# A change to a kernel

A Trainium2 kernel in raw Bass. Each change is traced through the code before it is run; then its result is given, and at the end why.

## The inputs

From the reference program:

~~~python
D_MODEL = 2048
BATCH = 1
SEQ = 256
DEPTH = 2
MIX = D_MODEL
D_MLA = MIX // 2
D_CONV = MIX - D_MLA
N_HEADS = 8
NOPE_DIM = 128
ROPE_DIM = 64
V_DIM = D_MLA // N_HEADS
QK_DIM = NOPE_DIM + ROPE_DIM
Q_LORA = 512
KV_LORA = 256
ROPE_THETA = 10000.0
Q_BLOCK = 128
CONV_K = 31
IN_COLS = Q_LORA + KV_LORA + ROPE_DIM + D_MLA + 2 * D_CONV + D_CONV
EPS = 1e-6
DEPTH_2 = 1
GRID_W = 64
D_MIX = D_MODEL
NH_A = 4
DH_A = D_MIX // 2 // NH_A
W_A = NH_A * DH_A
NH_B = 8
DH_B = (D_MIX - W_A) // NH_B
W_B = NH_B * DH_B
CHUNK = 64
WIN_ROWS_MAX = 8
WIN_COLS = 16
D_FF = ((8 * D_MODEL // 3 + 255) // 256) * 256
CONV_W = 3
N_MOD = 6
N_GATES = 4 * NH_A
IN_SIZES = (W_A, W_A, W_A, W_A, N_GATES, W_B, W_B, W_B)
IN_COLS_2 = sum(IN_SIZES)
IN_SPLITS = tuple(int(s) for s in np.cumsum(IN_SIZES)[:-1])
_drawn_inputs = setup_inputs
def setup_inputs(seed=0):
    out = dict(first_inputs(seed))
    for name, value in second_inputs(seed + 1).items():
        if name != "x":
            out[name + "_2"] = value
    return out
def setup_inputs(seed=0):
    import zlib
    import numpy as np
    out = dict(_drawn_inputs(seed))
    spreads = {}
    factors = {'ada_b': 2.794,
     'q_lat_g': 8.0,
     'kv_lat_g': 3.987,
     'q_norm_g': 8.0,
     'k_norm_g': 8.0,
     'glu_b': 8.0,
     'dw_b': 5.653,
     'conv_ln_g': 3.042,
     'conv_ln_b': 8.0,
     'b_pw': 5.612,
     'g_norm1_2': 8.0,
     'g_head_a_2': 45.2,
     'rpb_2': 8.0,
     'g_norm2_2': 8.0,
     'conv_b_2': 23.698,
     'g_final_2': 8.595}
    for name, (base, spread) in spreads.items():
        noise = np.random.default_rng([zlib.crc32(name.encode()), seed]).standard_normal(out[name].shape)
        drawn = base * np.exp(spread * noise) if base else spread * noise
        out[name] = __import__('jax').numpy.asarray(drawn.astype(out[name].dtype))
    for name, factor in factors.items():
        out[name] = (out[name] * factor).astype(out[name].dtype)
    return out
~~~

## The kernel

This version passes the check below. Parts that the changes do not touch are left out, as marked.

~~~python
from contextlib import ExitStack
import math
import concourse.bass as bass
from concourse import mybir
F32 = mybir.dt.float32
F32R = mybir.dt.float32r
I32 = mybir.dt.int32
ALU = mybir.AluOpType
ACT = mybir.ActivationFunctionType
AX_X = mybir.AxisListType.X
P = 128
T = 256
TT = T // P
DM = 2048
KT = DM // P
LAYERS = 2
NH = 8
NOPE, ROPE, QLORA, KVLORA = 128, 64, 512, 256
QK = NOPE + ROPE
HALF = ROPE // 2
DC = 1024
CT = DC // P
TAPS = 31
# ... lines 24 to 26 left out
GRID = 64
ROWS = T // GRID
# ... lines 29 to 31 left out
CB = 256
UK = 4
UNIT = UK * CB
RAW, PARTS = 8, 4
GROUP = 2048
AC = 1024
AU = KT * GROUP // AC
ASLOTS = 4
FSLOTS = 8
PAD = 2 * GRID - 1
HEADS_AHEAD = 4
MLSTM_FIRST = 3
MEAN_STEPS = (2, 8, 13)
LAST_MEAN_STEP = 1
VAR_STEP = 3
# ... lines 47 to 54 stand in the diff
ROPE_THETA = 10000.0
ROUND = 1.5 * 2.0 ** 23
PI_IN = 3.1415925
TWO_PI = (6.28125, 1.93500518798828125e-3, 3.01991598195675e-7)
class Product:
    def __init__(self, name, weights, blocks, cols, units, body, kind, hi, lo, col, ada=None, early=False):
        self.name, self.weights, self.blocks, self.cols = name, weights, blocks, cols
        self.native, self.unsplit = lo is None, 0
        self.units, self.body, self.kind, self.hi, self.lo = units, body, kind, hi, lo
        self.col, self.ada = col, ada
        self.early = early
        self.u0 = self.b0 = 0
    def unit(self, i, k, u):
        per = self.body * len(self.units)
        fixed = self.u0 + k * len(self.units) + u
        return i * per + fixed, fixed
def program(nc, a, out):
    ctx = ExitStack()
    base = -(-nc.sbuf_base // 32) * 32
    with ctx:
        def at(name, kb, shape, dt=F32):
            return nc.alloc_sbuf_tensor_at(name, shape, dt, offset=base + int(kb * 1024))
        def sem(name):
            return ctx.enter_context(nc.semaphore(name))
# ... lines 79 to 84 left out
        h_hi = at("h_hi", 80, [P, KT, T], F32R)
        h_lo = at("h_lo", 96, [P, KT, T], F32R)
# ... lines 87 to 95 left out
        par = at("par", 113, [P, 564])
        mod = at("mod", 115.25, [P, 12, KT])
# ... lines 98 to 101 left out
        c_act = at("c_act", 118 + 224 / 1024, [P, 2, KT])
# ... lines 103 to 110 left out
        ada_raw = at("ada_raw", W0, [P, ASLOTS, AC])
        ada_first = at("ada_first", 96, [P, FSLOTS - ASLOTS, AC])
        ada_acc = at("ada_acc", W0 + 16, [P, GROUP])
# ... lines 114 to 120 left out
        krope = at("krope", W0 + 31.5, [P, TT, ROPE])
# ... lines 122 to 131 left out
        UW = TAPS - 1 + T
        u_pad = at("u_pad", W1 + 16, [P, CT, UW])
# ... lines 134 to 147 left out
        sig = at("sig", W2 + 24, [P, 2, T])
# ... lines 149 to 155 left out
        kbT = at("kbT", B1 + 16, [P, NH, T])
        vb_tok = at("vb_tok", B1 + 24, [P, TT, DC])
        bias = at("bias", B1 + 32, [P, 2, NH, ROWS, GRID])
# ... lines 159 to 162 left out
        kaT = at("kaT", B1 + 24, [P, CT, T])
        va_tok = at("va_tok", B1 + 32, [P, TT, DC])
        ada_acc9 = at("ada_acc9", B1 + 48, [P, GROUP])
        oaT = at("oaT", B1 + 40, [P, CT, T])
# ... lines 167 to 196 left out
        g_free = [sem("g_free0"), sem("g_free1")]
        ada_loaded = [sem(f"ada_loaded{s}") for s in range(FSLOTS)]
        w_hi_done = sem("w_hi_done")
        w_split = sem("w_split")
# ... lines 201 to 206 stand in the diff
        ident_zero = sem("ident_zero")
        ident_done = sem("ident_done")
        ones_done = sem("ones_done")
        mask_done = sem("mask_done")
        silu_done = sem("silu_done")
        stat_ready = sem("stat_ready")
# ... lines 213 to 219 left out
        gap_summed = sem("gap_summed")
# ... lines 221 to 242 left out
        o_read = sem("o_read")
# ... lines 244 to 250 left out
        bias_masked = sem("bias_masked")
# ... lines 252 to 271 left out
        full = [(k, UK) for k in range(0, KT, UK)]
        prods = []
        def product(*args, **kw):
            g = Product(*args, **kw)
            if prods:
                g.u0 = prods[-1].u0 + prods[-1].blocks * len(prods[-1].units)
                g.b0 = prods[-1].b0 + prods[-1].blocks
                g.unsplit = prods[-1].unsplit + prods[-1].native * prods[-1].blocks * len(prods[-1].units)
            prods.append(g)
            return g
        def plain(start):
            return lambda i, k, B: start + (i * B + k) * CB
        O_ROPE, O_GATE = QLORA + KVLORA, QLORA + KVLORA + ROPE
        O_U, O_CG = O_GATE + DC, O_GATE + 3 * DC
        G = {}
        for l in range(LAYERS):
# ... lines 288 to 297 stand in the diff
            G["q", l] = product("q", a["w_q_up"][l], 4, 2 * QK, [(0, 2), (2, 2)], 4, "b",
                                lat[:, 0:4, :], None, lambda i, k, B: (i * B + k) * 2 * QK,
                                ada=(3 + 3 * l, 16, 1))
            G["pw", l] = product("pw", a["w_pw"][l], 4, CB, full[0:2], 4, "a", conv, None, plain(0),
                                 ada=(3 + 3 * l, 24, 1))
            G["outca", l] = product("outca", a["w_out"][l, DC:2 * DC], 4, CB, full[0:2], 4, "a", cgate, None, plain(0),
                                    ada=(4 + 3 * l, 0, 2))
            G["outcb", l] = product("outcb", a["w_out"][l, DC:2 * DC], 4, CB, full[0:2], 4, "a", cgate, None, plain(DM // 2),
                                    ada=(4 + 3 * l, 16, 2))
            G["outm", l] = product("outm", a["w_out"][l, 0:DC], 8, CB, full[0:2], 4, "a", m_hi, m_lo, plain(0))
        w2 = a["w_in_2"][0]
# ... lines 309 to 320 stand in the diff
        G["out2a"] = product("out2a", a["w_out_2"][0, 0:DC], 8, CB, full[0:2], 4, "a", hA_hi, hA_lo,
                             plain(0))
        G["upa"] = product("upa", a["w_up_2"][0], 2 * UP_FIRST, CB, full, 2, "a", h_hi, h_lo,
                           lambda i, k, B: i * CB + (1 - k) * DFF, ada=(11, 0, 0.5), early=True)
        G["upb"] = product("upb", a["w_up_2"][0], FT - 2 * UP_FIRST, CB, full, 2, "a", h_hi, h_lo,
                           lambda i, k, B: UP_FIRST * CB + i * CB + (1 - k) * DFF, early=True)
        G["down"] = product("down", a["w_down_2"][0], 8, CB,
                            [(k * FT // 12, (k + 1) * FT // 12 - k * FT // 12) for k in range(12)], 2, "a", G_hi, G_lo,
                            plain(0))
        after = {id(g): n for g, n in zip(prods, prods[1:] + [None])}
        PA, PB, PC = 236, 348, 476
# ... lines 332 to 338 left out
        for l in range(LAYERS):
            uses += ([f"norm{l}"] if l else []) + [f"mod{2 + 3 * l}", f"lat_q{l}", f"lat_kv{l}", f"mean{l}", f"var{l}",
# ... lines 341 to 344 left out
        USE = {n: i for i, n in enumerate(uses)}
        def stat_write(pe, use):
            if USE[use]:
                pe.wait_ge(stat_read, USE[use])
        def stat_wait(e, use):
            e.wait_ge(stat_ready, USE[use] + 1)
        X_TR, PAR_TR, KR_TR, QK_TR, Y_TR = 0, 8, [11, 28], [12, 29], 45
# ... lines 352 to 361 left out
        def acc_of(n):
            return {1: ada_acc1, 9: ada_acc9}.get(n, ada_acc)
# ... lines 364 to 397 left out
        def wait_loaded(e, g, i, k, u):
            per, fixed = g.body * len(g.units), g.unit(0, k, u)[1]
            e.wait_ge(w_loaded[fixed % RAW], i * (16 * per // RAW) + 16 * (fixed // RAW + 1))
        def wait_full(e, g, i, k):
            e.wait_ge(w_used, g.unit(i, k, len(g.units) - 1)[0] + 1)
        def wait_out(e, g):
            for p in range(2):
                e.wait_ge(g_free[p], 2 * ((g.b0 + g.blocks + 1 - p) // 2))
        def half(g, k, q):
            if g.kind == "s":
                return banks_g[(g.b0 + k) % 2][0][0:g.cols, 0:T]
            cols = T if g.kind == "a" else g.cols
            return banks_g[(g.b0 + k) % 2][q][:, 0:cols]
        def freed(ins, g, k):
            ins.then_inc(g_free[(g.b0 + k) % 2], 1)
        def wait_read(e, g, i, k, q):
            e.wait_ge(g_free[(g.b0 + k) % 2], i * g.body + (2 * ((g.b0 + k) // 2) + q + 1))
        def tile_of(t, i, k, q, B, first=0):
            return t[:, bass.ds(i * (2 * B) + (2 * k + q + first), 1), :].rearrange("p a b -> p (a b)")
# ... lines 417 to 424 left out
        def ada_pieces(before, u, units):
            if before is None or before[0].ada is None:
                return []
            g, i, k = before
            n, j0, each = g.ada
            per = int(g.body * len(g.units) * each)
            fixed = [j0 + f for v in units_beside(before, u, units) for f in range(math.ceil(v * each), math.ceil((v + 1) * each))]
            return [(n, i * per + f, i * (per // 2) + f // 2, f, i * (per // ASLOTS) + ((AU * (n - 2) + f) // ASLOTS + 2 * AU // FSLOTS + 1))
                    for f in fixed]
        block = ctx.enter_context(nc.Block())
        @block.sync
        def _(sp):
            def ada_load_first(n, j):
                w, grp, _ = groups[n]
                slot, c0 = (AU * n + j) % FSLOTS, grp * GROUP + j % 2 * AC
                src = w.rearrange("(p m) n -> p m n", m=KT)[:, j // 2:j // 2 + 1, c0:c0 + AC]
                sp.dma_start(first_slot(slot), src).then_inc(ada_loaded[slot], 16)
            def ada_load(n, m, fixed):
                w, grp, _ = groups[n]
                slot, c0 = fixed % ASLOTS, grp * GROUP + fixed % 2 * AC
                src = w.rearrange("(p m) n -> p m n", m=KT)[:, bass.ds(m, 1), c0:c0 + AC]
                sp.dma_start((ada_late if n == 11 else ada_raw)[:, slot:slot + 1, :], src).then_inc(ada_loaded[slot], 16)
            def load(g, i, k, before=None, _=None, __=None):
                if g is G["upa"] and before[0] is not g:
                    sp.wait_ge(hA_ready, NHA)
                for u, (k0, nk) in enumerate(g.units):
                    n, fixed = g.unit(i, k, u)
# ... lines 452 to 455 left out
                    dst = w_raw[:, fixed % RAW, 0:nk * g.cols].rearrange("p (k n) -> p k n", k=nk)
                    sp.dma_start(dst, src).then_inc(w_loaded[fixed % RAW], 16)
                    for m, j, row, f, _ in ada_pieces(before, u, len(g.units)):
                        if before[0] is G["upa"]:
                            wait_full(sp, G["out2a"], 1, G["out2a"].body - 1)
                        sp.wait_ge(ada_used, j + (AU * m - ASLOTS + 1))
                        ada_load(m, row, f)
            for n in range(2):
                for j in range(AU):
                    if n or j >= FSLOTS:
                        sp.wait_ge(ada_used, AU * n + j - FSLOTS + 1)
# ... lines 467 to 477 left out
        def _(pool):
# ... lines 479 to 487 left out
            pool.memset(eps_t[:], EPS)
            pool.memset(ones[:], 1.0).then_inc(ones_done, 1)
            link(pool.memset(causal[:], 0.0))
            for t in range(TT):
# ... lines 492 to 506 stand in the diff
                ins = pool.affine_select(out=lower[:, t, :], in_=lower[:, t, :], compare_op=ALU.is_ge,
                                         fill=FAR, base=-P * t, pattern=[[1, T]], channel_multiplier=-1)
            ins.then_inc(mask_done, 1)
            nrow = NH * (2 * WIN_ROWS - 1)
# ... lines 511 to 517 left out
            for r in range(ROWS):
                g0 = GRID * (r % 2)
                for h in range(NH):
                    src = bass.AP(rpb_pad.tensor, (h * (2 * WIN_ROWS - 1) + WIN_ROWS - 1 - r) * PAD,
                                  [[1, GRID], [PAD, ROWS], [1, GRID]])
                    pool.dma_start(bias[g0:g0 + GRID, r // 2, h], src).then_inc(bias_loaded, 16)
            pool.wait_ge(bias_loaded, 16 * ROWS * NH)
            every = bias[:].rearrange("p t h r c -> p (t h r) c")
            nv, near, outer = 2 * NH * ROWS, WIN_COLS // 2, GRID - WIN_COLS
            for g0 in range(0, P, GRID):
                left = every[g0:g0 + GRID, :, 0:outer]
                link(pool.affine_select(out=left, in_=left, compare_op=ALU.is_ge, fill=FAR,
                                        base=near - (GRID - 1), pattern=[[0, nv], [1, outer]],
                                        channel_multiplier=1))
                right = every[g0:g0 + GRID, :, WIN_COLS:GRID]
                ins = pool.affine_select(out=right, in_=right, compare_op=ALU.is_ge, fill=FAR,
# ... lines 534 to 539 stand in the diff
                                    pattern=[[-1, NHA], [0, P]], channel_multiplier=1))
# ... lines 541 to 548 stand in the diff
            def link(ins):
                steps[0] += 1
                ins.then_inc(act_step, 1)
                act.wait_ge(act_step, steps[0])
            act.dma_start(c_raw[:, 0, :], a["c"][0].rearrange("(p m) -> p m", m=KT)).then_inc(c_loaded, 16)
# ... lines 554 to 556 left out
            act.activation(c_act[:], c_raw[:], ACT.Silu).then_inc(silu_done, 1)
# ... lines 558 to 570 left out
            def tr_copy(n, dst):
                act.wait_ge(tr_ready, n + 1)
                sz = 1
                for d in dst.shape[1:]:
                    sz *= d
                src = ring3[n % 3][0:dst.shape[0], 0:sz]
# ... lines 577 to 582 stand in the diff
                    if done is not None and u == len(g.units) - 1 > 0:
                        done()
                    if not g.native:
                        if fixed >= PARTS:
                            act.wait_ge(w_used, n - PARTS + 1)
                        wait_loaded(act, g, i, k, u)
# ... lines 589 to 594 stand in the diff
                if done is not None and len(g.units) == 1:
                    done()
            def halves(g, dst, func, bias_of=None, view=lambda x: x, beside=None):
                def finish(i, k):
                    wait_full(act, g, i, k)
                    for q in range(2):
                        kw = {} if bias_of is None else {"bias": bias_of(i, k, q)}
                        freed(act.activation(dst(i, k, q), view(half(g, k, q)), func, **kw), g, k)
                ahead(act, g, prep, finish, beside)
            def narrow(g, dst):
                def finish(i, k):
                    wait_full(act, g, i, k)
                    for q in range(2):
                        cols = slice(q * P, (q + 1) * P)
                        freed(act.activation(dst[:, cols], half(g, k, 0)[:, cols], ACT.Copy), g, k)
                ahead(act, g, prep, finish)
            def norm_root(r, buf):
# ... lines 612 to 616 left out
                act.activation(rstd[:, 0, :], stat[:, 0:T], ACT.Sqrt, scale=1.0 / DM,
                               bias=eps_t[:]).then_inc(stat_read, 1)
            def norm(r, buf, shift):
                if r:
                    norm_root(r, buf)
                if shift is not None:
                    for t in range(KT):
                        act.wait_ge(t_ready, KT * r + t + 1)
                        act.activation(h_hi[:, t, :], buf[:, t, :], ACT.Identity,
                                       bias=mod[:, shift, t:t + 1]).then_inc(h_hi_ready, 1)
# ... lines 627 to 635 left out
            def attention(at_, lg, pt):
                def stage(_, s):
# ... lines 638 to 647 left out
                    if 0 <= h < NH:
                        n = NH * at_ + h
                        act.wait_ge(pt_ready, n + 1)
                        act.activation(pt[:, n % 2], bankT[:].rearrange("p (t q) -> p t q", t=TT),
                                       ACT.Copy).then_inc(pt_out, 1)
                return stage
            def split_hi(src, hi):
                act.activation(hi, src, ACT.Copy).then_inc(mix_hi_done, 1)
# ... lines 656 to 658 left out
            tr_copy(PAR_TR, par[:, 0:PB])
            tr_copy(PAR_TR + 1, par[:, PB:PB + 216])
# ... lines 661 to 665 left out
            for l in range(LAYERS):
                p0 = 118 * l
                norm(l, scr, 3 * l)
                g = G["lat", l]
                def full_copy(_, v, l=l):
                    if v < KT // 2:
                        for t in (2 * v, 2 * v + 1):
                            ins = act.activation(h_full[:, t, :], scr[:, t, :], ACT.Identity, bias=mod[:, 3 * l, t:t + 1])
                        if v == KT // 2 - 1:
                            ins.then_inc(h_full_ready, 1)
                halves(g, lambda i, k, q: lat[:, 2 * k + q, :], ACT.Copy, beside=full_copy)
                wait_out(act, G["lat", l])
# ... lines 678 to 691 stand in the diff
                    stat_wait(act, use)
                    ins = act.activation(rstd[:, s, :], stat[:, 0:T], ACT.Sqrt, scale=1.0 / n, bias=eps_t[:])
                    ins.then_inc(stat_read, 1)
                ahead(act, G["ub", l], prep, lambda i, k: gate_of_u(i, k, G["ub", l]))
                halves(G["gate", l], lambda i, k, q: gate[:, 2 * k + q, :], ACT.Silu)
                halves(G["cgate", l], lambda i, k, q: cgate[:, 2 * k + q, :], ACT.Silu)
                g = G["kv", l]
                def kv_out(i, k, g=g):
                    wait_full(act, g, i, k)
                    for q in range(2):
                        src = half(g, k, q)
                        act.activation(k_tok[:, q, k, 0:NOPE], src[:, 0:NOPE], ACT.Copy)
                        freed(act.activation(v_tok[:, q, k * P:(k + 1) * P], src[:, NOPE:2 * NOPE], ACT.Copy), g, k)
                ahead(act, g, prep, kv_out)
                link(act.activation(k_tok[:, :, :, NOPE:QK], krope[:].unsqueeze(2).to_broadcast([P, TT, NH, ROPE]), ACT.Copy))
                act.activation(k_sq[:], k_tok[:].rearrange("p t h d -> p (t h) d"), ACT.Square).then_inc(qk_squared, 1)
                act.wait_ge(stat_read, USE[f"mean{l}"] + 1)
                act.activation(ln_sq[:], conv[:], ACT.Square).then_inc(ln_squared, 1)
                def qk_root(s, l=l):
                    act.wait_ge(qk_ss, 2 * l + s + 1)
                    act.activation(ss[:, s, :], ss[:, s, :], ACT.Sqrt, scale=1.0 / QK,
                                   bias=eps_t[:]).then_inc(qk_std, 1)
                def channel_norm(_, n, l=l, p0=p0):
                    if n == VAR_STEP + 1:
                        stat_wait(act, f"var{l}")
                        act.activation(rstd[:, 0, :], stat[:, 0:T], ACT.Sqrt, scale=1.0 / DC,
                                       bias=eps_t[:]).then_inc(stat_read, 1)
                    if n == VAR_STEP + 3:
                        for c in range(CT):
                            if c % 4 == 0:
                                act.wait_ge(ln_scaled, 2 * l + c // 4 + 1)
                            act.activation(conv[:, c, :], conv[:, c, :], ACT.Silu, scale=par[:, p0 + 94 + c:p0 + 95 + c],
                                           bias=par[:, p0 + 102 + c:p0 + 103 + c]).then_inc(un_ready, 1)
# ... lines 725 to 731 left out
                for b in range(16):
                    dst = (qnT, knT, qrT, krT)[b // 4]
                    tr_copy(QK_TR[l] + b, dst[0:(P, ROPE)[b // 8], 2 * (b % 4):2 * (b % 4) + 2, :])
                attend = attention(l, logit, probT)
                def attend_and_split(_, s, l=l, attend=attend):
                    attend(0, s)
                    if s >= STAGES:
                        act.wait_ge(o_read, NH * (l + 1))
                        j = 4 * (s - STAGES)
                        if j < CT:
                            split_hi(gate[:, j:j + 4, :], m_hi[:, j:j + 4, :])
                ahead(act, G["outca", l], prep, none, attend_and_split)
                ahead(act, G["outcb", l], prep, none, lambda _, s: attend_and_split(_, s + HALF_STEPS))
                squares(G["outm", l], l + 1)
# ... lines 746 to 759 stand in the diff
                    act.wait_ge(rows_ready, 1)
                    act.wait_ge(gate_bias_loaded, 16)
                    for d in range(2):
                        act.activation(i_row[:, d, :], bankT[0:NHA, d * T:(d + 1) * T], ACT.Identity,
                                       bias=g_bias[:, 2 * d:2 * d + 1])
                        ins = act.activation(f_row[:, d, :], bankS[0:NHA, d * T:(d + 1) * T], ACT.Identity,
                                             bias=g_bias[:, 2 * d + 1:2 * d + 2])
                    link(ins)
                    link(act.activation(l_row[:], f_row[:], ACT.Abs))
                    link(act.activation(l_row[:], l_row[:], ACT.Exp, scale=-1.0))
                    act.activation(l_row[:], l_row[:], ACT.Ln, bias=1.0).then_inc(soft_ready, 1)
                elif s == MLSTM_FIRST:
                    stat_wait(act, "cols")
                    act.activation(a_col[:].rearrange("p d t h -> p (d t h)"), stat[:, 0:4 * NHA], ACT.Copy).then_inc(stat_read, 1)
                    act.wait_ge(stat_read, USE["cols"] + 1)
                h, d = divmod(s - MLSTM_FIRST, 3)
                if 0 <= h < NHA and d < 2:
# ... lines 777 to 780 left out
                    act.activation(floor_[:, d, :], bankT[:, T:2 * T], ACT.Exp, scale=-1.0).then_inc(decay_done, 1)
# ... lines 782 to 790 left out
            def head_root(h):
                stat_wait(act, f"hA{h}")
                act.activation(hstd[:, h % 2, :], stat[:, 0:T], ACT.Sqrt, scale=1.0 / DHA,
                               bias=eps_t[:]).then_inc(stat_read, 1)
# ... lines 795 to 803 left out
            def glu_act(i, k, g, i0):
                for q in range(2):
                    if k == 0:
                        wait_read(act, g, i, 0, q)
                        act.activation(glu[:, q, :], glu[:, q, :], ACT.Gelu,
                                       bias=par[:, bass.ds(i * 2 + 2 * i0 + PB + 40 + q, 1)]).then_inc(glu_out, 1)
                    else:
                        wait_read(act, g, i, 1, q)
                        act.activation(tile_of(G_hi, i, 0, q, 1, 2 * i0), glu[:, q, :], ACT.Copy).then_inc(G_hi_done, 1)
# ... lines 813 to 819 left out
        def _(dve):
# ... lines 821 to 825 left out
            def ada_zero(n):
                dve.memset(acc_of(n)[:], 0.0).then_inc(ada_zeroed, 1)
                dve.wait_ge(ada_zeroed, n + 1)
            def ada_add(n, j, m, fixed, rounds):
                slot, acc = fixed % ASLOTS, acc_of(n)[:, fixed % 2 * AC:(fixed % 2 + 1) * AC]
                dve.wait_ge(ada_loaded[slot], rounds * 16)
                if n or j >= 2:
                    dve.wait_ge(ada_used, j + (AU * n - 1))
                dve.scalar_tensor_tensor(out=acc, in0=(ada_late if n == 11 else ada_raw)[:, slot, :],
                                         scalar=c_act[:, 0 if n < 6 else 1, bass.ds(m, 1)],
                                         in1=acc, op0=ALU.mult, op1=ALU.add).then_inc(ada_used, 1)
            def mod_out(n):
                stat_wait(dve, f"mod{n}")
                b = groups[n][2]
                ins = dve.tensor_tensor(mod[:, n, :], stat[:, 0:KT], par[:, b:b + KT], ALU.add)
                ins.then_inc(stat_read, 1)
                dve.wait_ge(stat_read, USE[f"mod{n}"] + 1)
            def ada_start(n):
                for j in range(AU):
                    slot, c = (AU * n + j) % FSLOTS, slice(j % 2 * AC, (j % 2 + 1) * AC)
                    acc = acc_of(n)[:, c]
                    dve.wait_ge(ada_loaded[slot], 16 * ((AU * n + j) // FSLOTS + 1))
                    if n or j >= 2:
                        dve.wait_ge(ada_used, j + (AU * n - 1))
                    dve.scalar_tensor_tensor(out=acc, in0=first_slot(slot)[:, 0, :], scalar=c_act[:, 0, j // 2:j // 2 + 1],
                                             in1=acc, op0=ALU.mult, op1=ALU.add).then_inc(ada_used, 1)
            def prep(g, i, k, before=None, beside=None, done=None):
                for u, (k0, nk) in enumerate(g.units):
                    n, fixed = g.unit(i, k, u)
                    if done is not None and u == len(g.units) - 1 > 0:
                        done()
                    if not g.native:
                        dve.wait_ge(w_hi_done, n + 1 - g.unsplit)
                        sz = nk * g.cols
# ... lines 860 to 877 stand in the diff
                link(dve.reciprocal(rstd[:, 0, :], rstd[:, 0, :]))
            def norm(r, buf, gain, scale, shift):
                if r:
                    norm_root(r)
                if r in GAP_MOD:
                    dve.wait_ge(gap_summed, r)
                    b = groups[GAP_MOD[r]][2]
                    link(dve.tensor_tensor(mod[:, GAP_MOD[r], :], bankO[:, 0:KT], par[:, b:b + KT], ALU.add))
                if scale is not None:
                    link(dve.scalar_tensor_tensor(out=gainA[:], in0=mod[:, scale, :], scalar=1.0,
                                                  in1=par[:, gain:gain + KT], op0=ALU.add, op1=ALU.mult))
                    per_tile = gainA[:]
                else:
                    per_tile = par[:, gain:gain + KT]
                for t in range(KT + 2):
# ... lines 893 to 895 left out
                    if t >= 2 and shift is not None:
# ... lines 897 to 901 left out
            def attention(at_, lg, scale, mask_of, finish):
                def stage(_, s):
# ... lines 904 to 922 left out
                    if 0 <= h < NH:
                        dve.wait_ge(o_ready, NH * at_ + h + 1)
                        finish(h, bankO[:, 0:T]).then_inc(o_read, 1)
# ... lines 926 to 931 left out
            def residual(g, n, first=0, r=None):
                if r is not None:
                    dve.memset(sq_of[r][:, 1:3], 0.0).then_inc(sq_summed, 1)
                def finish(i, k):
                    if r is not None:
# ... lines 937 to 939 left out
                        dve.tensor_tensor(total, total, sq_of[r][:, (k + 1) % 2], ALU.add).then_inc(sq_summed, 1)
                    wait_full(dve, g, i, k)
                    for q in range(2):
                        x = tile_of(xT, i, k, q, g.body, first)
                        ins = dve.scalar_tensor_tensor(out=x, in0=half(g, k, q), scalar=col_of(mod[:, n, :], i, k, q, g.body, first),
# ... lines 945 to 956 left out
            link(dve.tensor_scalar(turns, ang, 0.5 / math.pi, ROUND, ALU.mult, ALU.add))
            link(dve.tensor_scalar(turns, turns, ROUND, None, ALU.subtract))
            for part in TWO_PI:
                link(dve.scalar_tensor_tensor(out=ang, in0=turns, scalar=-part, in1=ang, op0=ALU.mult, op1=ALU.add))
            link(dve.tensor_scalar(ang, ang, PI_IN, -PI_IN, ALU.min, ALU.max))
            link(dve.tensor_scalar(cosT[:], ang, 0.5 * math.pi, None, ALU.add))
            link(dve.tensor_scalar(turns, cosT[:], PI_IN, -2.0 * math.pi, ALU.is_gt, ALU.mult))
            link(dve.tensor_tensor(turns, turns, cosT[:], ALU.add))
            dve.tensor_scalar(turns, turns, PI_IN, -PI_IN, ALU.min, ALU.max).then_inc(rope_reduced, 1)
            dve.wait_ge(tr_read, PAR_TR + 3)
            norm_root(0)
# ... lines 968 to 974 stand in the diff
                p0 = 118 * l
                norm(l, scr, p0 + 48, 3 * l + 1, 3 * l)
                through(G["lat", l])
                through(G["krope", l])
# ... lines 979 to 992 stand in the diff
                mod_out(3 * l + 2)
                dve.wait_ge(stat_read, USE[f"lat_kv{l}"] + 1)
                link(dve.reciprocal(rstd[:], rstd[:]))
                for j in range(6):
                    ins = dve.scalar_tensor_tensor(out=lat[:, j, :], in0=lat[:, j, :], scalar=par[:, p0 + 64 + j:p0 + 65 + j],
                                                   in1=rstd[:, 0 if j < 4 else 1, :], op0=ALU.mult, op1=ALU.mult)
                ins.then_inc(lat_ready, 1)
                through(G["ub", l], lambda i, k: value_of_u(i, k, G["ub", l]))
                def convolve(steps, l=l, p0=p0):
                    for n in steps:
                        pair, k = divmod(n, TAPS)
                        for c in range(2):
                            ch = 2 * pair + c
                            acc, src = conv[:, ch, :], u_pad[:, ch, k:k + T]
                            w = dwT[:, l, ch, k:k + 1]
                            if k == 0:
                                ins = dve.tensor_scalar(acc, src, w, par[:, p0 + 86 + ch:p0 + 87 + ch], ALU.mult, ALU.add)
                            else:
                                dve.wait_ge(conv_tap, CT * TAPS * l + 2 * (n - 1) + c + 1)
                                ins = dve.scalar_tensor_tensor(out=acc, in0=src, scalar=w, in1=acc,
                                                               op0=ALU.mult, op1=ALU.add)
                            ins.then_inc(conv_tap, 1)
                wait_out(dve, G["ub", l])
# ... lines 1016 to 1021 left out
                dve.wait_ge(conv_tap, CT * TAPS * (l + 1))
                mean = stat[:, 0:T].unsqueeze(1).to_broadcast([P, CT, T])
                dve.scalar_tensor_tensor(out=conv[:], in0=mean, scalar=-1.0 / DC, in1=conv[:], op0=ALU.mult,
                                         op1=ALU.add).then_inc(stat_read, 1)
# ... lines 1026 to 1028 left out
                def qk_scale(s, x, gain, l=l):
                    dve.wait_ge(qk_std, 2 * l + s + 1)
                    link(dve.reciprocal(ss[:, s, :], ss[:, s, :]))
                    for t in range(TT):
                        for h in range(NH):
                            ins = dve.scalar_tensor_tensor(out=x[:, t, h, :], in0=x[:, t, h, :],
# ... lines 1035 to 1037 left out
                def qk_rotate(s, x, l=l):
# ... lines 1039 to 1044 left out
                    for j, (u, v) in enumerate(((x1, cos), (x2, sin), (x2, cos), (x1, sin))):
                        ins = dve.tensor_tensor(ropet[:, j], u, v, ALU.mult)
                    link(ins)
                    dve.tensor_tensor(x1, ropet[:, 0], ropet[:, 1], ALU.subtract)
                    dve.tensor_tensor(x2, ropet[:, 2], ropet[:, 3], ALU.add).then_inc(qk_ready, 1)
                def channel_norm(_, n, l=l):
                    if n == VAR_STEP + 2:
                        dve.wait_ge(stat_read, USE[f"var{l}"] + 1)
# ... lines 1053 to 1091 left out
            wait_out(dve, G["vb"])
            dve.wait_ge(bias_masked, 2)
# ... lines 1094 to 1124 left out
            def head_decay(n):
                dve.wait_ge(row_bcast, n + 1)
                dve.tensor_tensor(decay[:, n % 2], bankT[:, 0:T].unsqueeze(1).to_broadcast([P, TT, T]),
                                  (lower, causal)[n % 2][:], ALU.add).then_inc(decay_in, 1)
# ... lines 1129 to 1133 left out
            def head_output(n):
# ... lines 1135 to 1139 left out
                dve.wait_ge(stat_read, USE[f"den{h}_{d}"] + 1)
# ... lines 1141 to 1143 left out
                dst = hA[:, 2 * h:2 * h + 2, :] if d == 0 else htmp[:]
                dve.tensor_tensor(dst, pairT(bankO[:]), inv, ALU.mult).then_inc(num_read, 1)
                dve.wait_ge(num_read, n + 1)
                if d:
                    dve.tensor_tensor(hA[:, 2 * h:2 * h + 2, :], hA[:, 2 * h:2 * h + 2, :], htmp[:], ALU.add).then_inc(hA_done, 1)
# ... lines 1149 to 1169 left out
            def head_norm(h):
                dve.wait_ge(stat_read, USE[f"hA{h}"] + 1)
                link(dve.reciprocal(hstd[:, h % 2, :], hstd[:, h % 2, :]))
                for c in (2 * h, 2 * h + 1):
                    ins = dve.scalar_tensor_tensor(out=hA[:, c, :], in0=hA[:, c, :], scalar=par[:, PB + c:PB + c + 1],
# ... lines 1175 to 1188 left out
            def glu_dve(i, k, g, i0):
                wait_full(dve, g, i, k)
                for q in range(2):
                    if k == 0:
                        src, acc = half(g, k, q), glu[:, q, :]
                        w = [par[:, bass.ds(i * 2 + 2 * i0 + first + q, 1)] for first in (PB + 84, PC, PC + FT)]
                        dve.tensor_scalar(acc, src, w[1], None, ALU.mult).then_inc(glu_tap, 1)
                        dve.wait_ge(glu_tap, i * 4 + (4 * i0 + 2 * q + 1))
                        dve.scalar_tensor_tensor(out=acc[:, 1:T], in0=src[:, 0:T - 1], scalar=w[0], in1=acc[:, 1:T],
                                                 op0=ALU.mult, op1=ALU.add).then_inc(glu_tap, 1)
                        dve.wait_ge(glu_tap, i * 4 + (4 * i0 + 2 * q + 2))
                        ins = dve.scalar_tensor_tensor(out=acc[:, 0:T - 1], in0=src[:, 1:T], scalar=w[2],
                                                       in1=acc[:, 0:T - 1], op0=ALU.mult, op1=ALU.add)
                        freed(ins, g, k)
                    else:
                        dve.wait_ge(glu_out, i * 2 + (2 * i0 + q + 1))
                        ins = dve.tensor_tensor(glu[:, q, :], glu[:, q, :], half(g, k, q), ALU.mult)
                        freed(ins, g, k)
                if k == 1:
                    for q in range(2):
                        dve.wait_ge(G_hi_done, i * 2 + (2 * i0 + q + 1))
                        dve.tensor_tensor(tile_of(G_lo, i, 0, q, 1, 2 * i0), glu[:, q, :],
                                          tile_of(G_hi, i, 0, q, 1, 2 * i0).bitcast(F32), ALU.subtract).then_inc(G_ready, 1)
# ... lines 1212 to 1218 left out
        def _(pe):
            def multiply(g, beside=None, ready=None, by_tile=False):
                def step(i, k):
# ... lines 1222 to 1224 left out
                    for u, (k0, nk) in enumerate(g.units):
                        n, fixed = g.unit(i, k, u)
# ... lines 1227 to 1257 left out
            def summed(use, tiles, cols=T):
# ... lines 1259 to 1261 left out
                last.then_inc(stat_ready, 1)
            def reduce_mod(n):
                pe.wait_ge(ada_used, AU * (n + 1))
                stat_write(pe, f"mod{n}")
                acc = acc_of(n)
                for t in range(KT):
                    last = pe.matmul(stat[:, t:t + P], acc[:, t * P:(t + 1) * P], ones[:], start=True, stop=True)
                last.then_inc(stat_ready, 1)
            def norm_first(buf):
# ... lines 1271 to 1274 left out
                last.then_inc(stat_ready, 1)
            def norm(r):
# ... lines 1277 to 1284 left out
                if r in GAP_MOD:
                    pe.wait_ge(ada_used, AU * (GAP_MOD[r] + 1))
# ... lines 1287 to 1290 left out
                last.then_inc(stat_ready, 1)
                if r in GAP_MOD:
                    mod_tiles(range(GAP_FIRST, KT)).then_inc(gap_summed, 1)
# ... lines 1294 to 1297 left out
            def attention(at_, scores, v_of, lg, pt, skip=False):
                def stage(_, s):
# ... lines 1300 to 1304 left out
                    if 0 <= h < NH:
                        n = NH * at_ + h
                        pe.wait_ge(pt_out, n + 1)
                        if h:
                            pe.wait_ge(o_read, n)
# ... lines 1310 to 1329 left out
            for b in range(8):
                dst = tr_bank(X_TR + b)
# ... lines 1332 to 1338 left out
            for b, ss_ in enumerate(((0, 1, 2), (3, 4))):
                dst = tr_bank(PAR_TR + b)
# ... lines 1341 to 1346 left out
            dst = tr_bank(PAR_TR + 2)
# ... lines 1348 to 1355 left out
            for l in range(LAYERS):
# ... lines 1357 to 1361 left out
                wait_out(pe, G["krope", l])
                dst = tr_bank(KR_TR[l])
# ... lines 1364 to 1373 left out
                def mean(pair, l=l):
                    if pair == 0:
                        stat_write(pe, f"mean{l}")
                    pe.wait_ge(conv_tap, CT * TAPS * l + 2 * TAPS * (pair + 1))
                    for c in (2 * pair, 2 * pair + 1):
                        last = pe.matmul(stat[:, 0:T], ones[:], conv[:, c, :], start=(c == 0), stop=(c == CT - 1))
                    if pair == CT // 2 - 1:
                        last.then_inc(stat_ready, 1)
# ... lines 1382 to 1394 left out
                for b in range(16):
                    dst = tr_bank(QK_TR[l] + b)
# ... lines 1397 to 1421 left out
            wait_out(pe, G["vb"])
# ... lines 1423 to 1441 left out
            def mlstm(_, s):
# ... lines 1443 to 1449 left out
                elif s == MLSTM_FIRST:
# ... lines 1451 to 1458 left out
                    last.then_inc(stat_ready, 1)
# ... lines 1460 to 1491 left out
            pe.wait_ge(o_read, NH * 3)
# ... lines 1493 to 1502 left out
            for b in range(8):
                dst = tr_bank(Y_TR + b)
# ... lines 1505 to 1527 left out
~~~

## The check

Each version is built for the chip and then run in the instruction-level simulator with its race detector on. The run must end, and the outputs must be finite and agree with the reference within bounds. A version can fail by a data race, a semaphore race, a deadlock, NaN or inf, wrong values, a read of memory that it has not written, or a refusal by the build. The simulator fills memory that was never written with NaN and refuses most reads of bytes that still belong to an earlier tile. The race detector takes semaphore waits and drains, with what follows from them, as order. Queue order serves between TensorE's matmuls and transposes, except in the row-tile case below; on another engine it does not order a compute instruction's write after an earlier compute instruction's read, whatever the distance. It also counts as data races, when nothing orders them, two engines on one PSUM bank and 32-partition quadrant, reads included; two matmuls from different row tiles of one tiling mode into one bank and quadrant; and two Pool instructions in which different Q7 cores both read or both write the same 16 partitions, the cores being counted from each operand's start partition. A wait on an engine's compute instruction covers its earlier compute instructions. Most reads of SBUF or PSUM bytes last written under another tensor's name are refused, padding included.

## Change 1, to the kernel above

~~~diff
--- before.py
+++ after.py
@@ -47,8 +47,7 @@
 STAGES = NH + 5
 GAP_MOD = {1: 4, 2: 7, 3: 10}
 GAP_FIRST = 6
-ZEROED_EARLY = (2,)
-ZEROED_POOL = (5, 11)
+DVE_GROUPS = (0, 1, 11)
 MOD_STEP = 1
 UP_FIRST = 8
 HALF_STEPS = 8
@@ -201,6 +200,8 @@
         w_used = sem("w_used")
         ada_used = sem("ada_used")
         ada_zeroed = sem("ada_zeroed")
+        ada_scaled = sem("ada_scaled")
+        pool_zeroed = sem("pool_zeroed")
         const_loaded = sem("const_loaded")
         x_loaded = sem("x_loaded")
         c_loaded = sem("c_loaded")
@@ -288,10 +289,10 @@
             wi = a["w_in"][l]
             G["lat", l] = product("lat", wi, 3, CB, full, 3, "a", h_hi, h_lo, plain(0), ada=(2 + 3 * l, 0, 1))
             G["krope", l] = product("krope", wi, 1, ROPE, full, 1, "s", h_hi, h_lo, plain(O_ROPE), ada=(2 + 3 * l, 12, 1))
-            G["ua", l] = product("ua", wi, 4, CB, full, 2, "a", h_hi, h_lo,
-                                 lambda i, k, B: O_U + i * CB + (1 - k) * DC, ada=(2 + 3 * l, 16, 1))
-            G["ub", l] = product("ub", wi, 4, CB, full, 2, "a", h_hi, h_lo,
-                                 lambda i, k, B: O_U + 2 * CB + i * CB + (1 - k) * DC, ada=(3 + 3 * l, 0, 1))
+            G["ua", l] = product("ua", wi, 4, CB, full, 4, "a", h_hi, h_lo,
+                                 lambda i, k, B: O_U + k // 2 * CB + (1 - k % 2) * DC, ada=(2 + 3 * l, 16, 1))
+            G["ub", l] = product("ub", wi, 4, CB, full, 4, "a", h_hi, h_lo,
+                                 lambda i, k, B: O_U + (2 + k // 2) * CB + (1 - k % 2) * DC, ada=(3 + 3 * l, 0, 1))
             G["gate", l] = product("gate", wi, 4, CB, full, 4, "a", h_hi, h_lo, plain(O_GATE))
             G["cgate", l] = product("cgate", wi, 4, CB, full, 4, "a", h_full, None, plain(O_CG))
             G["kv", l] = product("kv", a["w_kv_up"][l], 8, CB, [(0, 2)], 8, "b", lat[:, 4:6, :], None, plain(0))
@@ -309,12 +310,12 @@
         O_KA, O_VA, O_OA, O_G = DC, 2 * DC, 3 * DC, 4 * DC
         O_QB = O_G + 4 * NHA
         G["qb"] = product("qb", w2, 4, CB, full, 2, "a", h_hi, h_lo, plain(O_QB))
-        G["kb"] = product("kb", w2, 4, CB, full, 2, "a", h_hi, h_lo, plain(O_QB + DC), ada=(8, 0, 1))
-        G["vb"] = product("vb", w2, 4, CB, full, 2, "b", h_hi, h_lo, plain(O_QB + 2 * DC), ada=(8, 16, 1))
+        G["kb"] = product("kb", w2, 4, CB, full, 4, "a", h_hi, h_lo, plain(O_QB + DC), ada=(8, 0, 1))
+        G["vb"] = product("vb", w2, 4, CB, full, 4, "b", h_hi, h_lo, plain(O_QB + 2 * DC), ada=(8, 16, 1))
         G["qa"] = product("qa", w2, 4, CB, full, 4, "a", h_hi, h_lo, plain(0))
-        G["ka"] = product("ka", w2, 4, CB, full, 2, "a", h_hi, h_lo, plain(O_KA), ada=(9, 0, 1))
-        G["va"] = product("va", w2, 4, CB, full, 2, "b", h_hi, h_lo, plain(O_VA), ada=(9, 16, 1))
-        G["oa"] = product("oa", w2, 4, CB, full, 2, "a", h_hi, h_lo, plain(O_OA), ada=(10, 0, 1))
+        G["ka"] = product("ka", w2, 4, CB, full, 4, "a", h_hi, h_lo, plain(O_KA), ada=(9, 0, 1))
+        G["va"] = product("va", w2, 4, CB, full, 4, "b", h_hi, h_lo, plain(O_VA), ada=(9, 16, 1))
+        G["oa"] = product("oa", w2, 4, CB, full, 4, "a", h_hi, h_lo, plain(O_OA), ada=(10, 0, 1))
         G["mg"] = product("mg", w2, 1, 4 * NHA, full, 1, "s", h_hi, h_lo, plain(O_G))
         G["out2b"] = product("out2b", a["w_out_2"][0, DC:2 * DC], 8, CB, full[0:2], 8, "a", qbT, None, plain(0),
                              ada=(10, 16, 1))
@@ -492,15 +493,34 @@
                 ins = pool.affine_select(out=causal[:, t, :], in_=causal[:, t, :], compare_op=ALU.is_ge,
                                          fill=FAR, base=P * t, pattern=[[-1, T]], channel_multiplier=1)
             ins.then_inc(mask_done, 1)
+            def ada_zero(n, free):
+                pool.wait_ge(*free)
+                pool.memset(acc_of(n)[:], 0.0).then_inc(pool_zeroed, 1)
+                pool.wait_ge(pool_zeroed, n - 1)
+            def ada_sum(n, j0=0, j1=AU):
+                for j in range(j0, j1):
+                    pool.wait_ge(ada_scaled, AU * (n - 2) + j + 1)
+                    if j >= 2:
+                        pool.wait_ge(ada_used, AU * n + j - 1)
+                    acc = acc_of(n)[:, j % 2 * AC:(j % 2 + 1) * AC]
+                    pool.tensor_tensor(acc, acc, ada_raw[:, j % ASLOTS, :], ALU.add).then_inc(ada_used, 1)
+                pool.wait_ge(ada_used, AU * n + j1)
+            def summed_by(n):
+                return stat_ready, USE[f"mod{n}"] + 1
             pool.wait_ge(mask_done, 1)
+            ada_zero(2, summed_by(0))
             for l in range(LAYERS):
+                ada_sum(3 * l + 2)
+                ada_zero(3 * l + 3, summed_by(3 * l + 2))
+                ada_sum(3 * l + 3)
                 wait_out(pool, G["pw", l])
                 link(pool.memset(qrT[ROPE:P], 0.0))
                 pool.memset(krT[ROPE:P], 0.0).then_inc(rope_padded, 1)
                 pool.wait_ge(rope_padded, l + 1)
+                ada_zero(3 * l + 4, summed_by(3 * l + 3))
+                ada_sum(3 * l + 4)
                 if l + 1 < LAYERS:
-                    pool.wait_ge(gap_summed, l + 1)
-                    pool.memset(ada_acc[:], 0.0).then_inc(ada_zeroed, 1)
+                    ada_zero(3 * l + 5, (gap_summed, l + 1))
             wait_out(pool, G["outm", LAYERS - 1])
             link(pool.memset(lower[:], 0.0))
             for t in range(TT):
@@ -534,6 +554,13 @@
                                         base=(GRID - 1) + near - 1 - WIN_COLS,
                                         pattern=[[0, nv], [-1, outer]], channel_multiplier=-1)
                 ins.then_inc(bias_masked, 1)
+            pool.wait_ge(bias_masked, 2)
+            ada_zero(8, (gap_summed, 2))
+            ada_sum(8)
+            ada_zero(9, (o_read, NH * 3))
+            ada_sum(9)
+            ada_zero(10, summed_by(8))
+            ada_sum(10, 0, AU // 2)
             wait_out(pool, G["mg"])
             link(pool.memset(sel[:], 0.0))
             link(pool.affine_select(out=sel[:], in_=sel[:], compare_op=ALU.not_equal, fill=1.0, base=0,
@@ -541,8 +568,8 @@
             pool.dma_start(g_bias[:], a["b_gates_2"][0].rearrange("(k r) -> r k", r=NHA),
                            allow_slow_non_contiguous=True).then_inc(gate_bias_loaded, 16)
             pool.memset(one_row[:], 1.0).then_inc(sel_done, 1)
-            pool.wait_ge(gap_summed, 3)
-            pool.memset(ada_acc[:], 0.0).then_inc(ada_zeroed, 1)
+            ada_sum(10, AU // 2)
+            ada_zero(11, (gap_summed, 3))
         @block.scalar
         def _(act):
             steps = [0]
@@ -577,6 +604,11 @@
                 if len(dst.shape) == 3:
                     src = src.rearrange("p (a b) -> p a b", b=dst.shape[2])
                 act.activation(dst, src, ACT.Copy).then_inc(tr_read, 1)
+            def ada_scale(n, j, m, fixed, rounds):
+                slot = fixed % ASLOTS
+                act.wait_ge(ada_loaded[slot], rounds * 16)
+                act.activation(ada_raw[:, slot, :], ada_raw[:, slot, :], ACT.Copy,
+                               scale=c_act[:, 0 if n < 6 else 1, m:m + 1]).then_inc(ada_scaled, 1)
             def prep(g, i, k, before=None, beside=None, done=None):
                 for u, (k0, nk) in enumerate(g.units):
                     n, fixed = g.unit(i, k, u)
@@ -589,6 +621,9 @@
                         sz = nk * g.cols
                         act.activation(w_hi[:, fixed % PARTS, 0:sz], w_raw[:, fixed % RAW, 0:sz],
                                        ACT.Copy).then_inc(w_hi_done, 1)
+                    for piece in ada_pieces(before, u, len(g.units)):
+                        if piece[0] not in DVE_GROUPS:
+                            ada_scale(*piece)
                     if beside is not None:
                         for v in units_beside(before, u, len(g.units)):
                             beside(before[1], v)
@@ -678,14 +713,16 @@
                 act.activation(lat_sq[:], lat[:], ACT.Square).then_inc(lat_squared, 1)
                 narrow(G["krope", l], kropeT)
                 def gate_of_u(i, k, g, l=l, p0=p0):
-                    if k == 1:
+                    if k % 2:
                         return
                     wait_full(act, g, i, k)
-                    wait_read(act, g, i - 1, 1, 1)
+                    if k:
+                        wait_read(act, g, i, k - 1, 1)
+                    else:
+                        wait_out(act, G["krope", l] if g is G["ua", l] else G["ua", l])
                     for q in range(2):
-                        ins = act.activation(sig[:, q, :], half(g, k, q), ACT.Sigmoid,
-                                             bias=par[:, bass.ds(i * 2 + p0 + 78 + q + (4 if g is G["ub", l] else 0), 1)])
-                        freed(ins, g, k)
+                        c = p0 + 78 + q + k + (4 if g is G["ub", l] else 0)
+                        freed(act.activation(sig[:, q, :], half(g, k, q), ACT.Sigmoid, bias=par[:, c:c + 1]), g, k)
                 ahead(act, G["ua", l], prep, lambda i, k: gate_of_u(i, k, G["ua", l]))
                 tr_copy(KR_TR[l], krope[:])
                 for s, (use, n) in enumerate(((f"lat_q{l}", QLORA), (f"lat_kv{l}", KVLORA))):
@@ -746,14 +783,14 @@
             norm(2, scr2, 6)
             flip = lambda x: x.rearrange("p (r c) -> p r c", c=GRID)
             halves(G["qb"], lambda i, k, q: flip(tile_of(qbT, i, k, q, 2))[:, :, ::-1], ACT.Copy, view=flip)
-            halves(G["kb"], lambda i, k, q: tile_of(kbT, i, k, q, 2), ACT.Copy)
-            halves(G["vb"], lambda i, k, q: vb_tok[:, q, bass.ds(i * (2 * CB) + k * CB, CB)], ACT.Copy)
+            halves(G["kb"], lambda i, k, q: kbT[:, 2 * k + q, :], ACT.Copy)
+            halves(G["vb"], lambda i, k, q: vb_tok[:, q, k * CB:(k + 1) * CB], ACT.Copy)
             attend = attention(2, logit2, probT2)
             halves(G["qa"], lambda i, k, q: tile_of(qaT, i, k, q, 4), ACT.Copy, beside=attend)
             act.wait_ge(o_read, NH * 3)
-            halves(G["ka"], lambda i, k, q: tile_of(kaT, i, k, q, 2), ACT.Copy)
-            halves(G["va"], lambda i, k, q: va_tok[:, q, bass.ds(i * (2 * CB) + k * CB, CB)], ACT.Copy)
-            halves(G["oa"], lambda i, k, q: tile_of(oaT, i, k, q, 2), ACT.Sigmoid)
+            halves(G["ka"], lambda i, k, q: kaT[:, 2 * k + q, :], ACT.Copy)
+            halves(G["va"], lambda i, k, q: va_tok[:, q, k * CB:(k + 1) * CB], ACT.Copy)
+            halves(G["oa"], lambda i, k, q: oaT[:, 2 * k + q, :], ACT.Sigmoid)
             narrow(G["mg"], g_T)
             def mlstm(_, s):
                 if s == 0:
@@ -860,18 +897,16 @@
                         dve.tensor_tensor(w_lo[:, fixed % PARTS, 0:sz], w_raw[:, fixed % RAW, 0:sz],
                                           w_hi[:, fixed % PARTS, 0:sz].bitcast(F32), ALU.subtract).then_inc(w_split, 1)
                     for piece in ada_pieces(before, u, len(g.units)):
-                        ada_add(*piece)
+                        if piece[0] in DVE_GROUPS:
+                            ada_add(*piece)
                     if beside is not None:
                         for v in units_beside(before, u, len(g.units)):
                             beside(before[1], v)
                 if done is not None and len(g.units) == 1:
                     done()
             def through(g, finish=none, beside=None):
-                if g.ada is not None and g.ada[1] == 0:
-                    if g.ada[0] in ZEROED_POOL:
-                        dve.wait_ge(ada_zeroed, g.ada[0] + 1)
-                    elif g.ada[0] not in ZEROED_EARLY:
-                        ada_zero(g.ada[0])
+                if g.ada is not None and g.ada[0] in DVE_GROUPS:
+                    dve.wait_ge(pool_zeroed, g.ada[0] - 1)
                 ahead(dve, g, prep, finish, beside)
             def norm_root(r):
                 dve.wait_ge(stat_read, USE[f"norm{r}"] + 1)
@@ -968,7 +1003,6 @@
             ada_zero(1)
             ada_start(1)
             mod_out(0)
-            ada_zero(2)
             mod_out(1)
             prep(prods[0], 0, 0)
             for l in range(LAYERS):
@@ -979,14 +1013,14 @@
                 dve.memset(u_pad[:, :, 0:TAPS - 1], 0.0).then_inc(u_done, 1)
                 def value_of_u(i, k, g, l=l, p0=p0):
                     first = 4 if g is G["ub", l] else 0
-                    if k == 0:
+                    if k % 2 == 0:
                         return
                     wait_full(dve, g, i, k)
-                    wait_read(dve, g, i, 0, 1)
+                    wait_read(dve, g, i, k - 1, 1)
                     for q in range(2):
-                        dst = u_pad[:, bass.ds(i * 2 + q + first, 1), TAPS - 1:UW].rearrange("p a b -> p (a b)")
-                        ins = dve.scalar_tensor_tensor(out=dst, in0=half(g, k, q),
-                                                       scalar=par[:, bass.ds(i * 2 + p0 + 70 + q + first, 1)],
+                        c = k - 1 + q + first
+                        ins = dve.scalar_tensor_tensor(out=u_pad[:, c, TAPS - 1:UW], in0=half(g, k, q),
+                                                       scalar=par[:, p0 + 70 + c:p0 + 71 + c],
                                                        in1=sig[:, q, :], op0=ALU.add, op1=ALU.mult)
                         freed(ins, g, k)
                 through(G["ua", l], lambda i, k: value_of_u(i, k, G["ua", l]))
~~~

### Trace

1. Hunks in order.
- Constants: `DVE_GROUPS = (0, 1, 11)` replaces the two ZEROED lists.
- Semaphores `ada_scaled` and `pool_zeroed` are added.
- ua, ub: body 2 to 4, column lambdas rewritten. kb, vb, ka, va, oa: body 2 to 4.
- Pool: `ada_zero` and `ada_sum` for groups 2 to 10, and zeroing of 11; the rope memsets now sit after `ada_sum(3l+3)`.
- Scalar: `ada_scale` multiplies a slot of `ada_raw` in place; `prep` calls it.
- Scalar `gate_of_u` and the five `halves` use static indices.
- Vector: `prep` adds only group 11, `through` waits `pool_zeroed`, `ada_zero(2)` goes, `value_of_u` becomes static.

2. Index rewrite. For ua the old column was `O_U + i*CB + (1-k)*DC`. The new blocks 0..3 give O_U+DC, O_U, O_U+CB+DC, O_U+CB: the same sequence. ub adds 2*CB as before. Gate bias `p0+78+q+k(+4)` at k=0,2 gives channels 0,1 and 2,3; value `c = k-1+q+first` at k=1,3 gives the same pairs, and `u_pad[:, c, ...]` is that tile. kbT, kaT and oaT at `2*k+q` run 0..7; the token columns `k*CB` run 0..768. All agree with the old forms.

3. `sig` reuse. Does scalar overwrite `sig` before vector has read it? At k=2 it does `wait_read(act, g, i, k - 1, 1)`, which is both frees of block 1, made by vector's reads. At ub k=0 it does `wait_out(act, ua)`, covering ua block 3. At ua k=0 it waits krope, whose frees scalar itself made earlier in `narrow`; the earlier layer's last reader, ub, is long behind. Vector waits `wait_read(dve, g, i, k - 1, 1)`, both sigmoids of the even block. No cycle: gate 0, value 1, gate 2, value 3.

4. Static `m`. `c_act[:, ..., m:m+1]` needs an integer row. Groups 2 to 10 come from lat (3/3), krope (1/1), ua, ub, q, pw, outca, outcb (4/4), kb, vb, ka, va, oa (now 4/4) and out2b (8/8): one trip each. How `ahead` passes i is left out, but the body change fits a constant i. upa keeps a loop and stays on vector with `bass.ds`.

5. Piece counts, AU = 16*2048/1024 = 32. Group 2: 12+4+16 = 32. Group 3: ub 16, q 8, pw 8. Group 4: outca 16, outcb 16. Group 8: 16+16; 9: 16+16; 10: oa 16, out2b 8*2 = 16. So `ada_scaled` reaches 32(n-2)+j+1 exactly at piece j of n, provided scalar runs `prep` for every product. lat, krope, ua, ub, kv, outca, outcb, kb to oa are printed; the q, pw and out2b lines are left out.

6. Slot lifetime. Piece (2,0) uses slot 0; the load waits `ada_used` >= 61, past piece 24 of group 1 (count 57), the last on slot 0. Piece (2,4) waits 65, which is Pool's sum of (2,0). Middle, (5,10): 167, the sum of (5,6). Last, (10,31): 348, the sum of (10,27). Scalar waits `ada_loaded[slot]`, Pool waits `ada_scaled`. Load, scale in place, read, reload are fully chained.

7. Two incrementers on `ada_used`. Can Pool's first increment overtake vector's 62 to 64? Scalar scales only inside `halves(lat)`, after `norm(0)` waited `t_ready`; vector made those after `mod_out(1)`, and `reduce_mod(1)` waited `ada_used` >= 64. At the other end, vector's first group 11 add waits only 351, yet `through(upa)` waits `pool_zeroed` >= 10, and Pool passed 352 before `ada_zero(11)`. Both handovers are ordered. The `pool_zeroed` calls run 2,3,4,5,6,7,8,9,10,11, so n-1 is the exact count.

8. Pool accumulation. The Trainium skill says consecutive Pool instructions are no barrier between Q7 cores. Here all operands start at partition 0, so each core keeps its partitions, and j >= 2 waits `AU*n + j - 1`, the sum of j-2 on that half. j=0 and 1 follow the `pool_zeroed` wait. For `ada_sum(10, 16)`, j=16 waits 335, already passed at 336. Operands are fp32 in SBUF, legal for Pool.

9. Accumulator reuse. `ada_acc` is zeroed for 2 after mod0's matmuls (`stat_ready`), 3 after mod2, 4 after mod3, 5 after `gap_summed` 1, 6 and 7 likewise, 8 after `gap_summed` 2, 10 after mod8, 11 after `gap_summed` 3. Group 1 has its own buffer; 9 is `ada_acc9` and needs `o_read` >= 24, the end of the windowed attention, the same wait scalar makes before writing `kaT`. The earlier tenant of `ada_acc9`'s bytes is in left-out lines, so its full list of readers is not visible.

10. Scalar operands. `Copy` with a `[P,1]` scale: the Trainium skill gives ACTIVATE a scale as a per-partition pointer. `c_act` is scalar's own write; vector consumed it before `t_ready`, so scalar's wait covers it. Multiply then add in fp32 matches the previous two ALU operations closely.

11. Deadlock through Pool, layer loop. Scalar may block in outca's prep at piece 4 until Pool sums (4,0). Pool first needs sum 3, whose last pieces come with prep of outca block 0, inside `ahead(pw)`; then `wait_out(pw)`, the rope memsets, and mod3's matmuls. The old vector code zeroed group 4 at the start of `through(outca)` in the same `ada_acc`, so mod3 was already summed by then. The rope padding is later, but only attention, beside outca, needs it. Likewise zero(3) needs mod2, which vector takes before `through(ub)`.

12. Deadlock, second half. Group 8's first four loads fit the slots; Pool reaches zero(8) after outm, the bias DMAs and masks. Some of those waits are left out, but their printed guards (`wait_out(outm)`, `bias_loaded`) need nothing from kb. zero(9) needs attention beside qa, finished before ka's pieces start. zero(10) needs mod8, which the old zeroing before oa already needed. The split of `ada_sum(10)` matters: oa's 16 pieces end by mg's first prep, then `wait_out(mg)`, `sel`, the gate-bias DMA and `one_row`, then out2b's pieces. mlstm stage 0 waits `gate_bias_loaded` beside out2b, and Pool issues that DMA before the second half. Summing all 32 first would have held it up; this order does not.

13. Removed waits. Vector no longer waits `ada_loaded` or `ada_used` for groups 2 to 10; `mod_out` still waits `stat_ready`, and the gap path `gap_summed`. No printed vector read of those accumulators remains without order.

14. Weighing. No printed line fails. The riskiest access is Pool's read of a scaled slot with SP reloading it, closed by `pool.wait_ge(ada_scaled, ...)` and SP's `ada_used` wait. Remaining doubt lies in left-out scalar prep lines, Pool's hidden waits and the earlier tenant of `ada_acc9`. The forecast is a pass.

Verdict before the run: it passes the check (chance of passing: 77 in 100).

### Result

The version passed the check. It also gave the right result on a Trainium2 chip.

## Why change 1 passed

A near version failed with a semaphore race:

~~~text
SemaphoreRace: DVE (I-6379) waits for semaphore $122 ada_zeroed >= 2, which can be met by DVE (I-6376) (incremented it to 2) and also by Pool (I-2257) (incremented it to 3): on hardware the wait may pass after either.
~~~

From that version to this one:

~~~diff
--- before.py
+++ after.py
@@ -202,4 +202,5 @@
         ada_zeroed = sem("ada_zeroed")
         ada_scaled = sem("ada_scaled")
+        pool_zeroed = sem("pool_zeroed")
         const_loaded = sem("const_loaded")
         x_loaded = sem("x_loaded")
@@ -495,6 +496,6 @@
             def ada_zero(n, free):
                 pool.wait_ge(*free)
-                pool.memset(acc_of(n)[:], 0.0).then_inc(ada_zeroed, 1)
-                pool.wait_ge(ada_zeroed, n + 1)
+                pool.memset(acc_of(n)[:], 0.0).then_inc(pool_zeroed, 1)
+                pool.wait_ge(pool_zeroed, n - 1)
             def ada_sum(n, j0=0, j1=AU):
                 for j in range(j0, j1):
@@ -504,4 +505,5 @@
                     acc = acc_of(n)[:, j % 2 * AC:(j % 2 + 1) * AC]
                     pool.tensor_tensor(acc, acc, ada_raw[:, j % ASLOTS, :], ALU.add).then_inc(ada_used, 1)
+                pool.wait_ge(ada_used, AU * n + j1)
             def summed_by(n):
                 return stat_ready, USE[f"mod{n}"] + 1
@@ -553,4 +555,5 @@
                                         pattern=[[0, nv], [-1, outer]], channel_multiplier=-1)
                 ins.then_inc(bias_masked, 1)
+            pool.wait_ge(bias_masked, 2)
             ada_zero(8, (gap_summed, 2))
             ada_sum(8)
@@ -904,5 +907,5 @@
             def through(g, finish=none, beside=None):
                 if g.ada is not None and g.ada[0] in DVE_GROUPS:
-                    dve.wait_ge(ada_zeroed, g.ada[0] + 1)
+                    dve.wait_ge(pool_zeroed, g.ada[0] - 1)
                 ahead(dve, g, prep, finish, beside)
             def norm_root(r):
~~~

The near version broke at the zeroing count, which had two engines behind it. Vector still zeroes groups 0 and 1 through `dve.memset(...).then_inc(ada_zeroed, 1)` and waits `dve.wait_ge(ada_zeroed, n + 1)`, so group 1 waits for 2. Pool now zeroes groups 2 to 11.

In the near version Pool incremented that same `ada_zeroed`. Pool's zeroing of group 2 is released by `summed_by(0)`, the `stat_ready` count of mod0. `reduce_mod(0)` needs `ada_used` at 32 and no printed line makes it wait for the zeroing of group 1. Pool's increment could therefore supply the second count. The message names this: DVE waits for `ada_zeroed >= 2`, met by DVE (I-6376) "and also by Pool (I-2257)". A wait met early would not prove the buffer zeroed before vector adds into it.

Here `then_inc(pool_zeroed, 1)` with `pool.wait_ge(pool_zeroed, n - 1)` gives Pool its own semaphore. Its ten calls run 2 to 11, so n - 1 is exact, and vector takes group 11 through `dve.wait_ge(pool_zeroed, g.ada[0] - 1)`. `ada_zeroed` is left to vector. The rule, that a wait must not be satisfiable by either of two unordered increments, comes from the message.

The trace in hindsight. The forecast was right. Step 7 decided it, by checking both incrementers of `ada_used` and counting `pool_zeroed`. It did not say why `ada_zeroed` had to be left to vector, so the near version's fault was only half met.

One false phrase, also in step 7: "Scalar scales only inside `halves(lat)`". Scaling also runs in krope, ua and later products; the first scaled piece is in lat, which suffices for the point. Step 9's "6 and 7 likewise", read after `gap_summed` 1, is wrong as well: these two wait for `summed_by(5)` and `summed_by(6)`, the `stat_ready` counts of mod5 and mod6. These counts recompute: 61, 65, 167 and 348 in step 6, 32 pieces per group in step 5, 335 and 336 in step 8.

The prep calls for q, pw and out2b, the setting of `t_ready`, Pool's hidden waits and the earlier tenant of `ada_acc9` rested on left-out lines; the check raised no fault on them. Step 12's remark on summing all 32 first is not run.

To carry over. When work moves to a second engine, list every increment of each semaphore it brings along. Check whether an increment from the new engine, released by some other event, could meet a wait that counts the old engine's increments.
